# A change to a kernel

A Trainium2 kernel in raw Bass for eight cores. Each change is traced through the code before it is run; then its result is given, and at the end why.

## The inputs

From the reference program:

~~~python
D_MODEL = 1024
BATCH = 2
SEQ = 8192
DEPTH = 1
POOL_WIDTH = D_MODEL // 2
POOL_WINDOWS = (2, 4, 8, 16)
N_POOL_GROUPS = len(POOL_WINDOWS)
POOL_GROUP = POOL_WIDTH // N_POOL_GROUPS
ATTN_WIDTH = D_MODEL // 2
N_HEADS = 4
HEAD_DIM = ATTN_WIDTH // (2 * N_HEADS)
V_DIM = 2 * HEAD_DIM
Q_BLOCK = 128
N_BRANCHES = 2
D_FF = 4 * D_MODEL
IN_WIDTH = POOL_WIDTH + 2 * ATTN_WIDTH + N_HEADS * V_DIM + N_BRANCHES * D_MODEL
EPS = 1e-6
def setup_inputs(seed: int = 0) -> dict:
    key = jax.random.key(seed)
    ks = jax.random.split(key, 20)
    f32 = jnp.float32
    nrm = lambda k, shape, s: (jax.random.normal(k, shape, f32) * s).astype(f32)
    return {
        "x": nrm(ks[0], (BATCH, SEQ, D_MODEL), 1.0),
        "norm1_g": 1.0 + nrm(ks[1], (DEPTH, D_MODEL), 0.05),
        "w_in": nrm(ks[2], (DEPTH, D_MODEL, IN_WIDTH), D_MODEL ** -0.5),
        "gate_b": nrm(ks[3], (DEPTH, N_BRANCHES * D_MODEL), 0.02),
        "pool_w": nrm(ks[4], (DEPTH, N_POOL_GROUPS, POOL_GROUP, POOL_GROUP), POOL_GROUP ** -0.5),
        "pool_scale": 1.0 + nrm(ks[5], (DEPTH, POOL_WIDTH), 0.05),
        "q_norm_g": 1.0 + nrm(ks[6], (DEPTH, HEAD_DIM), 0.05),
        "k_norm_g": 1.0 + nrm(ks[7], (DEPTH, HEAD_DIM), 0.05),
        "lambda_q1": nrm(ks[8], (DEPTH, HEAD_DIM), 0.1),
        "lambda_k1": nrm(ks[9], (DEPTH, HEAD_DIM), 0.1),
        "lambda_q2": nrm(ks[10], (DEPTH, HEAD_DIM), 0.1),
        "lambda_k2": nrm(ks[11], (DEPTH, HEAD_DIM), 0.1),
        "subln_g": 1.0 + nrm(ks[12], (DEPTH, V_DIM), 0.05),
        "w_branch_a": nrm(ks[13], (DEPTH, POOL_WIDTH, D_MODEL), POOL_WIDTH ** -0.5),
        "w_branch_b": nrm(ks[14], (DEPTH, N_HEADS * V_DIM, D_MODEL), (N_HEADS * V_DIM) ** -0.5),
        "w_out": nrm(ks[15], (DEPTH, D_MODEL, D_MODEL), D_MODEL ** -0.5),
        "norm2_g": 1.0 + nrm(ks[16], (DEPTH, D_MODEL), 0.05),
        "w_ff1": nrm(ks[17], (DEPTH, D_MODEL, D_FF), D_MODEL ** -0.5),
        "w_ff2": nrm(ks[18], (DEPTH, D_FF, D_MODEL), D_FF ** -0.5),
    }
~~~

## The kernel

This version passes the check below. Parts that the changes do not touch are left out, as marked.

~~~python
import math
from contextlib import ExitStack
import numpy as np
import concourse.bass as bass
import concourse.mybir as mybir
from concourse.bass_utils import run_bass_kernel_spmd
from concourse.alu_op_type import AluOpType as ALU
F32 = mybir.dt.float32
BF16 = mybir.dt.bfloat16
U8 = mybir.dt.uint8
AF = mybir.ActivationFunctionType
D = 1024
# ... lines 13 to 15 left out
EPS = 1e-6
# ... lines 17 to 20 left out
NG = 16
# ... lines 22 to 35 left out
    def toks(self, off, n, count, name=""):
        first = self.tok(off, n, name)
        more = [Tok(name) for _ in range(count - 1)]
        for t in more:
            t.r = dict(first.r)
            self.regs.append((off, off + n, t))
        return [first] + more
    def tok(self, off, n, name=""):
        new = Tok(name)
        keep = []
        for lo, hi, o in self.regs:
            if lo < off + n and off < hi:
                o.dead = True
                for ins in ([o.w] if o.w is not None else []) + list(o.r.values()):
                    cur = new.r.get(ins.stream)
                    if cur is None or cur.idx < ins.idx:
                        new.r[ins.stream] = ins
                if not (off <= lo and hi <= off + n):
                    keep.append((lo, hi, o))
            else:
                keep.append((lo, hi, o))
        keep.append((off, off + n, new))
        self.regs = keep
        return new
class Ins:
    __slots__ = ("eng", "fn", "waits", "stream", "idx", "signal")
    def __init__(self, eng, fn, stream):
        self.eng = eng
        self.fn = fn
        self.waits = []
        self.stream = stream
        self.idx = None
        self.signal = False
class Prog:
# ... lines 70 to 78 left out
    def emit(self, eng, fn, reads=(), writes=(), stream=None):
# ... lines 80 to 82 left out
        st = self.streams.setdefault(sname, [])
        ins.idx = len(st)
# ... lines 85 to 108 left out
        for sn, d in need.items():
            d.signal = True
            wd[sn] = d.idx
            ins.waits.append(d)
# ... lines 113 to 120 left out
    def finalize(self, nc, sems, final_waits):
        val = {}
        for sname, st in self.streams.items():
# ... lines 124 to 133 left out
        def run(eng):
# ... lines 135 to 141 left out
            for d in final_waits.get(eng, ()):
                e.wait_ge(sems[d.stream], val[id(d)])
        return run
def I(name, *a, **k):
    return lambda e: getattr(e, name)(*a, **k)
# ... lines 147 to 149 left out
    def get(self, n):
        n = (n + 63) // 64 * 64
        for r in self.ranges:
            if r[1] - r[0] >= n:
                o = r[0]
                r[0] += n
                return o
        raise RuntimeError(f"arena OOM for {n}: {self.ranges}")
SCRATCH = 8192
ARENA_BYTES = 212736 + 16384 - SCRATCH
GB = 8256
VS = 130
def build_nc():
    nc = bass.Bass("TRN2", target_bir_lowering=False, dynamic_dma_scratch_size=SCRATCH)
    def din(name, shape):
        return nc.dram_tensor(name, shape, F32, kind="ExternalInput").ap()
# ... lines 166 to 184 left out
    x1s = nc.dram_tensor("x1s", [2048, D], F32, kind="Internal").ap()
    def dbf(name, shape):
        return nc.dram_tensor(name, shape, BF16, kind="Internal").ap()
# ... lines 188 to 193 left out
    hsp = dbf("hsp", [NG * 128, 1024])
    P = Prog()
    M = Mem()
    es = ExitStack()
    with es:
        arena = es.enter_context(nc.sbuf_tensor("arena", [128, ARENA_BYTES], U8))
# ... lines 200 to 206 stand in the diff
        def view(off, shape, dt):
            esz = 4 if dt == F32 else 2
            n = 1
            for d_ in shape:
                n *= d_
            v = arena[:, off:off + n * esz].bitcast(dt)
            if len(shape) == 2:
                return v.rearrange("p (a b) -> p a b", b=shape[1])
            if len(shape) == 1:
                return v
            return v.rearrange("p (a b c) -> p a b c", b=shape[1], c=shape[2])
        def bank(i):
            return psum[:, 512 * i:512 * (i + 1)]
        tb = [Tok(f"bank{i}") for i in range(8)]
# ... lines 221 to 230 left out
        Q0 = A0.get(16384)
        T0 = A0.get(0)
# ... lines 233 to 235 left out
        small = view(o_small, [128], F32)
        biasv = view(o_bias, [NDIST * 16], F32)
        R = [KV0 + 4 * GB * i for i in range(4)]
        t_const = Tok("const"); t_small = Tok("small"); t_bias = Tok("bias"); t_tri = Tok("tri")
        t_g1c = Tok("g1c"); t_lamc = Tok("lamc")
        o_cst = KV0 + 9 * GB
        cstv = view(o_cst, [384], F32)
        t_cst = M.tok(o_cst, 1536, "cst")
        t_warm = Tok("warm")
        P.emit("dve", I("memset", small[:, 92:93], 1.0), writes=[t_warm])
# ... lines 246 to 251 stand in the diff
        KTg = [view(KV0 + g * GB, [4, 512], BF16) for g in range(NG)]
        Vg = [view(KV0 + g * GB + 4096, [4, 4 * VS], BF16) for g in range(NG)]
        QT = [view(Q0 + 4096 * s, [4, 512], BF16) for s in range(4)]
# ... lines 255 to 257 left out
        o_wm = [T0, T0 + 8192, T0 + 16384]
        o_hT = [T0 + 24576, T0 + 32768]
        o_xs = [T0 + 40960 + 4096 * i for i in range(3)]
        o_hb = [T0 + 53248, T0 + 55296]
        o_sq = [T0 + 57344, T0 + 58368, T0 + 68608]
# ... lines 263 to 269 stand in the diff
        t_hT = [M.toks(o, 8192, 4, "hT") for o in o_hT]
        sqs = [view(o, [512], BF16) for o in o_sq]; t_sq = [M.tok(o, 1024, "sq") for o in o_sq]
# ... lines 272 to 274 left out
        t_sc = [Tok(f"sc{i}") for i in range(8)]
# ... lines 276 to 311 left out
        def norm_pieces(srcs):
            NA, NB_ = [], []
# ... lines 314 to 346 left out
        t_hsp = [Tok(f"hsp{g}") for g in range(NG)]
# ... lines 348 to 350 left out
        def proj_pieces(g):
# ... lines 352 to 377 left out
            def v_piece(r):
                def piece():
                    flush_pend(1 if r == 0 else 0)
                    if r == 2:
                        P.emit("sync", I("dma_start", out=hsp[g * 128:(g + 1) * 128, :].rearrange("p (k t) -> p k t", t=128),
                                         in_=hT[:, :, 0:128]), reads=[th[0]], writes=[t_hsp[g]], stream="shs")
                    bi = 5 + r % 2
# ... lines 385 to 391 stand in the diff
                return piece
            def k_piece(h):
                def piece():
                    bi = kqb()
# ... lines 396 to 402 stand in the diff
            def q_piece():
                bi = kqb()
                for h in range(4):
# ... lines 406 to 412 stand in the diff
                def piece():
                    fn()
# ... lines 415 to 426 left out
        t_stg = [[M.tok(o + 8192 * hk, 8192, "stg") for hk in range(2)] for o in stg_off]
        stgv = [view(o, [8, 512], F32) for o in stg_off]
        def load_wm(i, hk):
            P.emit("sync", I("dma_start", out=stgv[i][:, hk * 4:hk * 4 + 4, :],
                             in_=w_qkv[i * 128:(i + 1) * 128, hk * 2048:(hk + 1) * 2048].rearrange("p (k c) -> p k c", c=512)),
                   writes=[t_stg[i][hk]], stream=f"lws{i}{hk}")
        def conv_wm(i, w_, hk, eng, ks=range(4)):
            for kc in [4 * hk + k for k in ks]:
# ... lines 435 to 454 stand in the diff
        lamv = view(o_lam, [256], F32)
        t_lam = M.tok(o_lam, 1024, "lam")
        o_subg = T0 + 69632
        subgv = view(o_subg, [128], F32)
        t_subg = M.tok(o_subg, 512, "subg")
# ... lines 460 to 495 left out
        def both(*fns):
            def f():
                for fn in fns:
                    fn()
            return f
# ... lines 501 to 515 left out
        for g in range(NG):
# ... lines 517 to 519 left out
            if g == 0:
                L1 = pa_ld[-4:]
                A[0] = both(NA[2], A[0], L1[0], L1[1])
                A[1] = both(NA[3], A[1], NB_[2], lambda: conv_wm(1, wk, 0, "act"), lambda: load_wm(2, 0), L1[2])
                A[2] = both(A[2], NB_[3], lambda: conv_wm(1, wk, 1, "dve", (0, 1)), lambda: conv_wm(1, wk, 1, "act", (2, 3)))
                A[5] = both(A[5], L1[3], lambda: load_wm(2, 1))
# ... lines 526 to 533 stand in the diff
                NA, NB_ = N1, B1
                if g == 2 or g == 3:
                    NA = NA + [NH[g - 2]]; NB_ = NB_ + [NHB[g - 2]]
# ... lines 537 to 548 left out
        o_hT3 = T0 + 16384
# ... lines 550 to 553 left out
        NPT = 3
        o_pl = [T0 + 55424, T0 + 56448]
        o_PT = [T0 + 49280 + 2048 * i for i in range(NPT)]
        o_Oev = T0 + 57472
# ... lines 558 to 564 stand in the diff
        on = view(o_on, [4, 128], BF16)
        Oev = view(o_Oev, [4, 2, 129], F32)
# ... lines 567 to 570 left out
        t_t = M.tok(o_t, 2048, "t"); t_o = M.tok(o_o, 2048, "o"); t_on = M.tok(o_on, 1024, "on")
        t_Oev = M.tok(o_Oev, 4160, "Oev")
        t_rz = Tok("rz"); t_ssq = Tok("ssq"); t_rs = Tok("rs")
# ... lines 574 to 598 left out
        T = {}
        def lazy(name, off, n):
# ... lines 601 to 607 stand in the diff
        uT = view(o_uT, [4, 144], F32)
        sb_ = [view(o, [4, 144], F32) for o in o_s]
        pooled_ = [view(o, [512], BF16) for o in o_pl]
        dq = []
        wp = view(o_wp, [4, 128], BF16); gbv = view(o_gb, [16], F32); corrv = view(o_corr, [4, 16], F32)
        ring = [view(o, [4096], BF16) for o in o_ring]
        merged = view(o_merged, [8, 512], BF16)
        xr = [view(o, [512], F32) for o in o_xr]
        t_x1d = [[Tok("x1d") for _ in range(4)] for _ in range(4)]
        wu3 = view(o_gt[0], [8, 512], BF16)
        def load_small():
            T["wp"] = M.tok(o_wp, 1024, "wp")
            P.emit("sync", I("dma_start", out=view(o_wp, [512], BF16), in_=wpb), reads=[t_pcp], writes=[T["wp"]], stream="lsm")
# ... lines 621 to 642 stand in the diff
                       reads=[t_wch[n], t_pcab], writes=[t], stream=f"rg{k}")
            elif kind == "wo":
# ... lines 645 to 665 stand in the diff
        def G(mms, fin, gap=1, pre=None):
            return dict(mms=mms, fin=fin, gap=gap, pre=pre)
        def grp_halo(g):
            st = {}
            def mk(kc):
                def f():
                    if kc == 0:
                        st["b"] = pick()
                    P.emit("pe", I("matmul", bank(st["b"])[:, 0:256], lhsT=wu3[:, kc, g * 128:(g + 1) * 128], rhs=hTh[:, kc, :],
                                   start=(kc == 0), stop=(kc == 7)), reads=[T["wu"], t_hTh], writes=[tb[st["b"]]])
                return f
# ... lines 677 to 680 left out
        def grp_u(s, g, wuv, wtok, after=None):
            st = {}
            def mk(kc):
                def f():
# ... lines 685 to 692 stand in the diff
                t_uT = lazy("uT", o_uT, 2304)
                t_s = [lazy(f"s{i}", o_s[i], 2304) for i in range(2)]
# ... lines 695 to 717 left out
                def pooled():
# ... lines 719 to 721 left out
                    P.emit("dve", I("scalar_tensor_tensor", out=pooled_[g % 2].rearrange("p (b t) -> p b t", t=128), in0=cur[:, :, 16:144],
                                    scalar=1.0 / POOL_W[g], in1=uT[:, :, 16:144], op0=ALU.mult, op1=ALU.subtract),
                           reads=[tcur, t_uT], writes=[t_pl])
# ... lines 725 to 735 stand in the diff
                flush_dq()
# ... lines 737 to 739 left out
            def fin():
                t = lazy("mixed", o_mixed, 4096)
                if inattn[0]:
                    P.emit("dve", I("tensor_scalar", out=mixed[:, g, :], in0=bank(st["b"]), scalar1=small[:, 24 + g:25 + g], scalar2=None,
                                    op0=ALU.mult), reads=[tb[st["b"]], t_small], writes=[t])
# ... lines 745 to 752 stand in the diff
            def mk(kc):
# ... lines 754 to 765 stand in the diff
                P.emit("act", I("activation", out=gts[gi], in_=bank(st["b"]), func=AF.Tanh, scale=0.5,
                                bias=gbv[:, br * 8 + fo:br * 8 + fo + 1]),
# ... lines 768 to 773 left out
        def grp_br(s, fo, br):
            st = {}
            gi = (fo % 2) * 2 + br
            def mk(j):
                def f():
# ... lines 779 to 785 stand in the diff
                    else:
                        rhs, tr = onT[:, s % 2, j * 512:(j + 1) * 512], t_onS[s % 2]
                    P.emit("pe", I("matmul", bank(st["b"]), lhsT=ring[k][:, c0:c0 + 128], rhs=rhs, start=(j == 0), stop=(j == 3)),
                           reads=[T[f"ring{k}"], tr], writes=[tb[st["b"]]])
                return f
            def fin():
                P.emit("dve", I("scalar_tensor_tensor", out=gts[gi], in0=gts[gi], scalar=1.0, in1=bank(st["b"]), op0=ALU.add, op1=ALU.mult),
                       reads=[tb[st["b"]]], writes=[T[f"gt{gi}"]])
                if br == 1:
                    yb_done[s] += 1
# ... lines 796 to 826 stand in the diff
                return f
            def fin():
# ... lines 829 to 842 stand in the diff
            return G([mk(kc) for kc in range(8)], fin)
        def F3(s, after_gates=None):
            out = []
            for fo in range(9):
                if fo < 8:
                    out += [grp_gate(s, fo, 0), grp_gate(s, fo, 1, after_gates if fo == 7 else None)]
                if fo > 0:
                    out += [grp_br(s, fo - 1, 0), grp_br(s, fo - 1, 1)]
            return out
        def F4(s):
# ... lines 853 to 880 stand in the diff
                if cur_g[0] is None:
                    if prio:
                        prio.pop(0)()
                        ready[0] = pe_ns[0] + 850
# ... lines 885 to 892 stand in the diff
                    if cur_g[0]["pre"]:
                        cur_g[0]["pre"]()
                        ready[0] = pe_ns[0] + 850
                        return
                g = cur_g[0]
                g["mms"][cur_g[1]]()
                cur_g[1] += 1
                pe_ns[0] += 216
                budget -= 1
                if cur_g[1] == len(g["mms"]):
                    cur_g[0] = None
                    g["fin"]()
                    ready[0] = pe_ns[0] + (850 if g["gap"] == 1 else 1700)
                    return
        order = [(s, h) for s in (3, 2, 1, 0) for h in range(4)]
        tiles = []
        for idx, (s, h) in enumerate(order):
# ... lines 910 to 926 left out
        NT = len(tiles)
        ptc = [0]
        sc_ = [0]
        def emit_qk(tl):
# ... lines 931 to 942 left out
            c0 = 256 * i0
            bc = bcol(d, r, h)
            rd = [tb[2 * sp + 1]] + ([tb[2 * sp]] if i0 < 2 else [])
            tl["mark"] = Tok("mark")
# ... lines 947 to 957 stand in the diff
            last = tl.get("last", False)
            for i in range(i0, 4):
                g = 4 * s + i - d
                for c in range(2):
                    a = i * 2 + c
                    ob = bank(4 + a // 3)[:, 129 * (a % 3):129 * (a % 3) + 129]
                    P.emit("pe", I("matmul", ob, lhsT=PT[pt][:, a * 128:(a + 1) * 128], rhs=Vg[g][:, r, h * VS:h * VS + 129],
# ... lines 965 to 1010 stand in the diff
            heads_done[s] += 1
            onstate[0] = None
            bi = pick()
            b7 = bank(bi).bitcast(BF16)
            for i in range(4):
                P.emit("pe", I("transpose", out=b7[:, i * 128:(i + 1) * 128], in_=on[:, i, :], identity=ident),
                       reads=[t_on, t_const], writes=[tb[bi]])
            P.emit("dve", I("tensor_copy", out=onT[:, s % 2, h * 512:(h + 1) * 512], in_=b7[:, 0:512]),
                   reads=[tb[bi]], writes=[t_onS[s % 2]])
# ... lines 1020 to 1024 left out
        def load_w(which, q, j):
            tl_, o_, src, tok, sn = ((t_w1, o_w1, w1_b, t_pc1, 0), (t_w2, o_w2, w2_b, t_pc2, 4))[which]
            if tl_[q] is None:
                tl_[q] = M.tok(o_[q], 16384, f"w{which}{q}")
            P.emit("sync", I("dma_start", out=view(o_[q] + j * 4096, [2048], BF16), in_=src[q * 128:(q + 1) * 128, j * 2048:(j + 1) * 2048]),
                   reads=[tok], writes=[tl_[q]], stream=f"lf{sn + q}")
        LAG = 2
        hooks = {}
        def at(i, fn):
            hooks.setdefault(i, []).append(fn)
        starts = [i for i, t_ in enumerate(tiles) if t_.get("first")]
        ends = [i for i, t_ in enumerate(tiles) if t_.get("last")]
        for idx, (s, h) in enumerate(order):
            e = ends[idx]
# ... lines 1039 to 1048 stand in the diff
                at(22 + 12 * n + q, lambda n=n, q=q: fold_mul(n, q))
        assert not early
# ... lines 1051 to 1053 left out
        def prep3():
            load_small()
# ... lines 1056 to 1078 stand in the diff
                for g in first_yb:
                    g["nb"] = ends[eidx] + 18
# ... lines 1081 to 1085 left out
        for q in range(4):
            base = ends[7] if q < 2 else ends[11]
            for j in range(4):
# ... lines 1089 to 1095 stand in the diff
        o_ost = [T0 + 32768, T0 + 63488]
        xn = [view(o, [1024], F32) for o in o_xn]
        hb3 = [view(o, [1024], BF16) for o in o_hb3]
        g2bv = view(o_g2, [1024], F32)
        rl = [view(o, [512], F32) for o in o_rl]
        ost = [view(o, [1024], F32) for o in o_ost]
        o_aT = Q0
# ... lines 1103 to 1108 stand in the diff
        def load_g2():
            T["g2"] = M.tok(o_g2, 4096, "g2")
            P.emit("sync", I("dma_start", out=g2bv, in_=g2b), writes=[T["g2"]], stream="ld_g2")
        def p3b_norm(n, s):
            d = n % 2
            LD, NA, NB_ = [], [], []
            for blk in range(4):
# ... lines 1116 to 1123 left out
                def pa(blk=blk, st=st, ld=ld):
# ... lines 1125 to 1128 left out
                    tx = T[f"xn{kx}"]; th = lazy(f"hb3{k}", o_hb3[k], 2048)
                    g2v, g2k = (g2t, "g2t") if n == 0 else (g2bv, "g2")
                    ss = small[:, 8 + c:9 + c]
                    P.emit("act", I("activation", out=hb3[k], in_=xn[kx], func=AF.Square, accum_out=ss),
                           reads=[tx], writes=[th, t_sc[c]])
# ... lines 1134 to 1141 stand in the diff
                    norm_B(hb3[k], T[f"hb3{k}"], h2Ts[d][:, :, blk * 128:(blk + 1) * 128], [t_h], nb())
                LD.append(ld)
                NA.append(pa)
                NB_.append(pb)
            return LD, NA, NB_
# ... lines 1147 to 1153 stand in the diff
        BUD = {3: 1, 2: 2, 1: 3, 0: 4}
        for i in range(NT):
# ... lines 1156 to 1167 stand in the diff
            if g is None:
                if prio:
# ... lines 1170 to 1174 left out
                    g["pre"]()
            for k in range(cur_g[1], len(g["mms"])):
# ... lines 1177 to 1202 stand in the diff
        finals = {}
        def p3b_comp(n, s):
# ... lines 1205 to 1246 left out
        for n, s in enumerate((3, 2, 1, 0)):
            A = p3b_comp(n, s)
            if n + 1 < 4:
# ... lines 1250 to 1256 stand in the diff
            else:
                for a in A:
# ... lines 1259 to 1305 left out
    blk = np.kron(np.eye(2, dtype=np.float32), np.ones((64, 64), np.float32))
# ... lines 1307 to 1357 left out
~~~

## The check

Each version is built for the chip and then run in the instruction-level simulator with its race detector on. The run must end, and the outputs must be finite and agree with the reference within bounds. A version can fail by a data race, a semaphore race, a deadlock, NaN or inf, wrong values, a read of memory that it has not written, or a refusal by the build. The simulator fills memory that was never written with NaN and refuses most reads of bytes that still belong to an earlier tile.

## Change 1, to the kernel above

~~~diff
--- before.py
+++ after.py
@@ -200,7 +200,7 @@
         psum = es.enter_context(nc.psum_tensor("psum", [128, 4096], F32))
         stream_names = list(ENGS) + ["ld_c0", "ld_c1", "ld_cp", "ldx0", "ldx1", "ldx2", "lws00", "lws01", "lws10", "lws11", "lws20", "lws21", "shs",
                                      "pcab", "pco", "pcp", "pc1", "pc2", "fst0", "fst1", "fwr0", "fwr1", "lxr2", "lxr3", "lsm", "lwu", "lht", "rg0", "rg1", "rg2",
-                                     "lxr0", "lxr1", "ldn0", "ldn1", "ldn2", "ldn3", "sx0", "sx1", "sx2", "sx3", "ldo0", "ldo1",
+                                     "lxr0", "lxr1", "lxr4", "lxr5", "lht0", "ldn0", "ldn1", "ldn2", "ldn3", "sx0", "sx1", "sx2", "sx3", "ldo0", "ldo1",
                                      "so0", "so1", "ld_g2", "ld_g1", "ld_sg"] + [f"lf{i}" for i in range(8)]
         sems = {n: es.enter_context(nc.semaphore(n)) for n in stream_names}
         block = es.enter_context(nc.Block())
@@ -246,6 +246,7 @@
         P.emit("act", I("activation", out=small[:, 93:94], in_=small[:, 92:93], func=AF.Ln), reads=[t_warm], writes=[t_warm])
         def first_consts():
             P.emit("sync", I("dma_start", out=cstv, in_=cst), writes=[t_cst], stream="ld_cp")
+            LD[1]()
             P.emit("sync", I("dma_start", out=small[:, 24:38], in_=smalls), writes=[t_small, t_g1c], stream="ld_c0")
             for i, o_, t_ in ((0, o_ident, t_const), (2, o_blk, t_const), (1, o_tri, t_tri)):
                 P.emit("dve", I("tensor_copy", out=view(o_, [128], BF16), in_=cstv[:, 128 * i:128 * (i + 1)]), reads=[t_cst], writes=[t_])
@@ -263,7 +264,7 @@
         o_lnr = [T0 + 59392, T0 + 61440]
         o_hTh = T0 + 63488
         wv, wk, wq = [view(o, [8, 512], BF16) for o in o_wm]
-        t_wm = [M.tok(o, 8192, "wm") for o in o_wm]
+        t_wm = [M.toks(o, 8192, 8, "wm") for o in o_wm]
         xs = [view(o, [1024], F32) for o in o_xs]; t_xs = [M.tok(o, 4096, "xs") for o in o_xs]
         hbs = [view(o, [1024], BF16) for o in o_hb]; t_hb = [M.tok(o, 2048, "hb") for o in o_hb]
         hTs = [view(o, [8, 512], BF16) for o in o_hT]
@@ -385,7 +386,7 @@
                     for kc in range(8):
                         P.emit("pe", I("matmul", bank(bi), lhsT=hT[:, kc, r * 128:(r + 1) * 128], rhs=wv[:, kc, :],
                                        start=(kc == 0), stop=(kc == 7)),
-                               reads=[t_wm[0], th[r]], writes=[tb[bi]])
+                               reads=[t_wm[0][kc], th[r]], writes=[tb[bi]])
                     P.emit("dve", I("tensor_copy", out=Vg[g][:, r, :].rearrange("p (h e) -> p h e", e=VS)[:, :, 0:128],
                                     in_=bank(bi).rearrange("p (h e) -> p h e", e=128)),
                            reads=[tb[bi]], writes=[t_V[g]])
@@ -396,7 +397,7 @@
                     for kc in range(8):
                         P.emit("pe", I("matmul", bank(bi), lhsT=wk[:, kc, h * 128:(h + 1) * 128], rhs=hT[:, kc, :],
                                        start=(kc == 0), stop=(kc == 7)),
-                               reads=[t_wm[1]] + th, writes=[tb[bi]])
+                               reads=[t_wm[1][kc]] + th, writes=[tb[bi]])
                     flush_pend(1)
                     norm_tail(bi, 37, KTg[g][:, h, :], t_KT[g], bank)
                 return piece
@@ -406,7 +407,7 @@
                     for kc in range(8):
                         P.emit("pe", I("matmul", bank(bi)[:, h * 128:(h + 1) * 128], lhsT=wq[:, kc, h * 128:(h + 1) * 128],
                                        rhs=hT[:, kc, 0:128], start=(kc == 0), stop=(kc == 7)),
-                               reads=[t_wm[2], th[0]], writes=[tb[bi]])
+                               reads=[t_wm[2][kc], th[0]], writes=[tb[bi]])
                 flush_pend(1)
                 norm_tail(bi, 36, QT[g // 4][:, :, (g % 4) * 128:(g % 4 + 1) * 128], t_Q[g // 4], None)
             def cast_piece(fn, last):
@@ -435,20 +436,21 @@
                 sc = small[:, 28 + kc:29 + kc]
                 if eng == "act":
                     P.emit("act", I("activation", out=w_[:, kc, :], in_=stgv[i][:, kc, :], func=AF.Copy, scale=sc),
-                           reads=[t_stg[i][hk], t_g1c], writes=[t_wm[i]])
+                           reads=[t_stg[i][hk], t_g1c], writes=[t_wm[i][kc]])
                 else:
                     P.emit(eng, I("tensor_scalar", out=w_[:, kc, :], in0=stgv[i][:, kc, :], scalar1=sc, scalar2=None, op0=ALU.mult),
-                           reads=[t_stg[i][hk], t_g1c], writes=[t_wm[i]])
+                           reads=[t_stg[i][hk], t_g1c], writes=[t_wm[i][kc]])
         NA, NB_ = norm_pieces(group_srcs(0))
         LD = pa_ld[:4]
         A_first = proj_pieces(0)
         LD[0]()
         first_consts()
-        load_wm(0, 0); LD[1](); load_wm(0, 1); LD[2]()
+        load_wm(0, 0); load_wm(0, 1); LD[2]()
         NA[0](); NB_[0]()
         LD[3](); load_wm(1, 0); load_wm(1, 1)
-        conv_wm(0, wv, 0, "dve")
         NA[1](); NB_[1]()
+        conv_wm(0, wv, 0, "dve", (0, 1))
+        conv_wm(0, wv, 0, "act", (2, 3))
         conv_wm(0, wv, 1, "dve", (0, 1))
         conv_wm(0, wv, 1, "act", (2, 3))
         o_lam = T0 + 67584
@@ -526,8 +528,9 @@
                 first_q = A.pop()
                 A.append(late_consts)
             if g == 1:
-                A[2] = both(A[2], lambda: conv_wm(2, wq, 0, "dve"))
-                A[3] = both(A[3], lambda: conv_wm(2, wq, 1, "dve"), first_q)
+                A[0] = both(A[0], lambda: conv_wm(2, wq, 0, "act"))
+                A[1] = both(A[1], lambda: conv_wm(2, wq, 1, "act"))
+                A[3] = both(A[3], first_q)
             if g == 2:
                 A[0] = both(A[0], lam_calc)
             if g + 1 < NG:
@@ -558,7 +561,7 @@
         o_on = T0 + 62144
         o_ring = [R[3] + 8192 * i for i in range(3)]
         o_merged = R[3] + 24576
-        o_xr = [Q0 + 12288, Q0 + 14336, T0 + 63488, T0 + 65536]
+        o_xr = [Q0 + 12288, Q0 + 14336, T0 + 63488, T0 + 65536, Q0 + 8192, Q0 + 10240]
         onT = view(o_onT, [2, 4 * 512], BF16)
         tmp = view(o_t, [4, 128], F32)
         oo = view(o_o, [4, 128], F32)
@@ -601,7 +604,8 @@
             if name not in T:
                 T[name] = M.tok(off, n, name)
             return T[name]
-        hT3 = view(o_hT3, [8, 512], BF16)
+        o_hTs = {3: o_hT3, 2: o_hT3, 1: o_hT3, 0: R[0] + 24576}
+        hT3 = {k: view(o, [4, 8, 128], BF16) for k, o in o_hTs.items()}
         uh = view(o_uh, [4, 256], F32)
         gts = [view(o, [512], F32) for o in o_gt]
         mixed = view(o_mixed, [4, 512], BF16)
@@ -621,22 +625,24 @@
             for nm, off, n, v_, src in (("gb", o_gb, 64, gbv, gate_b), ("corr", o_corr, 256, view(o_corr, [64], F32), corr)):
                 T[nm] = M.tok(off, n, nm)
                 P.emit("sync", I("dma_start", out=v_, in_=src), writes=[T[nm]], stream="lsm")
+        def half_gb():
             P.emit("dve", I("tensor_scalar", out=gbv, in0=gbv, scalar1=0.5, scalar2=None, op0=ALU.mult),
                    reads=[T["gb"]], writes=[T["gb"]])
         def load_wu3():
             T["wu"] = M.tok(o_gt[0], 8192, "wu3")
             P.emit("sync", I("dma_start", out=view(o_gt[0], [4096], BF16), in_=wub), reads=[t_wub], writes=[T["wu"]], stream="lwu")
+        def hkey(s):
+            return "hT0" if s == 0 else "hT3"
         def load_hT(s):
-            th = lazy("hT3", o_hT3, 8192)
+            assert s > 0 or not inattn[0]
+            th = lazy(hkey(s), o_hTs[s], 8192)
             for b in range(4):
                 g = 4 * s + b
-                P.emit("sync", I("dma_start", out=hT3[:, :, b * 128:(b + 1) * 128],
-                                 in_=hsp[g * 128:(g + 1) * 128, :].rearrange("p (k t) -> p k t", t=128)),
-                       reads=[t_hsp[g]], writes=[th], stream="lht")
-        ringc = [0]
-        def ring_load(kind, n=0):
-            k = ringc[0] % 3
-            ringc[0] += 1
+                P.emit("sync", I("dma_start", out=view(o_hTs[s] + 2048 * b, [1024], BF16), in_=hsp[g * 128:(g + 1) * 128, :]),
+                       reads=[t_hsp[g]], writes=[th], stream="lht0" if s == 0 else "lht")
+        slot_of = {}
+        def ring_load(k, kind, n, s):
+            slot_of[(kind, n, s)] = k
             t = lazy(f"ring{k}", o_ring[k], 8192)
             if kind == "fo":
                 P.emit("sync", I("dma_start", out=ring[k][:, 0:3072], in_=wch[n * 128:(n + 1) * 128, :]),
@@ -645,21 +651,13 @@
                 P.emit("sync", I("dma_start", out=ring[k], in_=wob[n * 128:(n + 1) * 128, :]), reads=[t_pco], writes=[t], stream=f"rg{k}")
             else:
                 P.emit("sync", I("dma_start", out=ring[k], in_=wub), reads=[t_wub], writes=[t], stream=f"rg{k}")
-            return k
         seq = []
         for s in (3, 2, 1, 0):
-            seq += [("fo", n) for n in range(8)]
-            seq += [("wo", 0), ("wu", 0), ("wo", 1)] if s > 0 else [("wo", 0), ("wo", 1)]
-        seqi = [0]
-        def ring_next():
-            if seqi[0] < len(seq):
-                ring_load(*seq[seqi[0]])
-                seqi[0] += 1
-        use = [0]
-        def ring_use():
-            k = use[0] % 3
-            use[0] += 1
-            return k
+            seq += [("fo", n, s) for n in range(8)]
+            seq += [("wu", 0, s), ("wo", 0, s), ("wo", 1, s)] if s > 0 else [("wo", 0, s), ("wo", 1, s)]
+        def ring_next(k):
+            if seq:
+                ring_load(k, *seq.pop(0))
         inattn = [True]
         def pick():
             return 7 if inattn[0] else nb()
@@ -685,8 +683,8 @@
                     if kc == 0:
                         st["b"] = pick()
                     w_ = wuv()
-                    P.emit("pe", I("matmul", bank(st["b"]), lhsT=w_[:, kc, g * 128:(g + 1) * 128], rhs=hT3[:, kc, :],
-                                   start=(kc == 0), stop=(kc == 7)), reads=[wtok(), T["hT3"]], writes=[tb[st["b"]]])
+                    P.emit("pe", I("matmul", bank(st["b"]), lhsT=w_[:, kc, g * 128:(g + 1) * 128], rhs=hT3[s][:, :, kc, :],
+                                   start=(kc == 0), stop=(kc == 7)), reads=[wtok(), T[hkey(s)]], writes=[tb[st["b"]]])
                 return f
             def fin():
                 flush_dq()
@@ -725,11 +723,15 @@
                 dq.append(pooled)
                 if after:
                     after()
-            return G([mk(kc) for kc in range(8)], fin)
+            g_ = G([mk(kc) for kc in range(8)], fin)
+            g_["chain"] = True
+            return g_
         def flush_dq(n=99):
             while dq and n > 0:
                 dq.pop(0)()
                 n -= 1
+                if not dq:
+                    dq_t[0] = tile_no[0]
         def grp_pm(g):
             st = {}
             def f():
@@ -745,8 +747,9 @@
                 else:
                     P.emit("act", I("activation", out=mixed[:, g, :], in_=bank(st["b"]), func=AF.Copy, scale=small[:, 24 + g:25 + g]),
                            reads=[tb[st["b"]], t_small], writes=[t])
-            return G([f], fin)
-        rfo = {}
+            g_ = G([f], fin)
+            g_["chain"] = True
+            return g_
         def grp_gate(s, fo, br, after=None):
             st = {}
             gi = (fo % 2) * 2 + br
@@ -754,12 +757,10 @@
                 def f():
                     if kc == 0:
                         st["b"] = pick()
-                        if br == 0:
-                            rfo[(s, fo)] = ring_use()
-                    k = rfo[(s, fo)]
+                    k = slot_of[("fo", fo, s)]
                     c0 = kc * 256 + br * 128
-                    P.emit("pe", I("matmul", bank(st["b"]), lhsT=ring[k][:, c0:c0 + 128], rhs=hT3[:, kc, :],
-                                   start=(kc == 0), stop=(kc == 7)), reads=[T[f"ring{k}"], T["hT3"]], writes=[tb[st["b"]]])
+                    P.emit("pe", I("matmul", bank(st["b"]), lhsT=ring[k][:, c0:c0 + 128], rhs=hT3[s][:, :, kc, :],
+                                   start=(kc == 0), stop=(kc == 7)), reads=[T[f"ring{k}"], T[hkey(s)]], writes=[tb[st["b"]]])
                 return f
             def fin():
                 t = lazy(f"gt{gi}", o_gt[gi], 2048)
@@ -779,7 +780,7 @@
                     if j == 0:
                         st["b"] = pick()
                         assert br == 0 or heads_done[s] == 4
-                    k = rfo[(s, fo)]
+                    k = slot_of[("fo", fo, s)]
                     c0 = 2048 + br * 512 + j * 128
                     if br == 0:
                         rhs, tr = mixed[:, j, :], T["mixed"]
@@ -796,31 +797,30 @@
                     t = lazy("merged", o_merged, 8192)
                     P.emit("dve", I("tensor_tensor", out=merged[:, fo, :], in0=gts[gi - 1], in1=gts[gi], op=ALU.add),
                            reads=[T[f"gt{gi - 1}"], T[f"gt{gi}"]], writes=[t])
-                    ring_next()
+                    ring_next(slot_of[("fo", fo, s)])
             g_ = G([mk(j) for j in range(4)], fin)
             g_["yb"] = br == 1
             return g_
         xrc = [0]
         outq = [(s, hf, blk) for s in (3, 2, 1, 0) for hf in range(2) for blk in range(4)]
+        def xk(n):
+            return n % 4 if n < 8 else (n - 8) % 6
         def load_xr(n):
             if n >= len(outq):
                 return
             s, hf, blk = outq[n]
-            k = n % 4
+            k = xk(n)
             t = lazy(f"xr{k}", o_xr[k], 2048)
             g = 4 * s + blk
             P.emit("sync", I("dma_start", out=xr[k], in_=xkv[g * 512:g * 512 + 128, hf * 512:(hf + 1) * 512]),
                    writes=[t], stream=f"lxr{k}")
-        rwo = {}
         def grp_out(s, hf, blk, after=None):
             st = {}
             def mk(kc):
                 def f():
                     if kc == 0:
                         st["b"] = pick()
-                        if blk == 0 and (s, hf) not in rwo:
-                            rwo[(s, hf)] = ring_use()
-                    k = rwo[(s, hf)]
+                    k = slot_of[("wo", hf, s)]
                     P.emit("pe", I("matmul", bank(st["b"]), lhsT=merged[:, kc, blk * 128:(blk + 1) * 128],
                                    rhs=ring[k][:, kc * 512:(kc + 1) * 512], start=(kc == 0), stop=(kc == 7)),
                            reads=[T[f"ring{k}"], T["merged"]], writes=[tb[st["b"]]])
@@ -829,14 +829,14 @@
                 n = xrc[0]
                 xrc[0] += 1
                 assert outq[n] == (s, hf, blk)
-                k = n % 4
+                k = xk(n)
                 P.emit("dve", I("scalar_tensor_tensor", out=xr[k], in0=bank(st["b"]), scalar=0.5, in1=xr[k], op0=ALU.mult, op1=ALU.add),
                        reads=[tb[st["b"]]], writes=[T[f"xr{k}"]])
                 r0 = s * 512 + blk * 128
-                P.emit("sync", I("dma_start", out=x1s[r0:r0 + 128, hf * 512:(hf + 1) * 512], in_=xr[k]),
+                P.emit("pool", I("dma_start", out=x1s[r0:r0 + 128, hf * 512:(hf + 1) * 512], in_=xr[k]),
                        reads=[T[f"xr{k}"]], writes=[t_x1d[s][blk]], stream=f"sx{s}")
                 if blk == 3:
-                    ring_next()
+                    ring_next(slot_of[("wo", hf, s)])
                 load_xr(n + 4)
                 if after:
                     after()
@@ -853,28 +853,22 @@
             o = {(hf, b): grp_out(s, hf, b) for hf in range(2) for b in range(4)}
             if s == 0:
                 return [o[(hf, b)] for hf in range(2) for b in range(4)]
-            cur = {}
             def wuv():
-                return ring[cur["k"]].rearrange("p (k c) -> p k c", c=512)
+                return ring[slot_of[("wu", 0, s)]].rearrange("p (k c) -> p k c", c=512)
             def wtok():
-                return T[f"ring{cur['k']}"]
-            us = [grp_u(s - 1, g, wuv, wtok, ring_next if g == 3 else None) for g in range(4)]
-            u0 = us[0]["mms"][0]
-            def first_u():
-                cur["k"] = ring_use()
-                u0()
-            us[0]["mms"][0] = first_u
+                return T[f"ring{slot_of[('wu', 0, s)]}"]
+            us = [grp_u(s - 1, g, wuv, wtok, (lambda: ring_next(slot_of[("wu", 0, s)])) if g == 3 else None) for g in range(4)]
             oo_ = [o[(hf, b)] for hf in range(2) for b in range(4)]
             p_ = [grp_pm(g) for g in range(4)]
-            return [oo_[0], us[0], oo_[1], oo_[2], us[1], p_[0], oo_[3], oo_[4], us[2], p_[1], oo_[5], oo_[6], us[3], p_[2], oo_[7], p_[3]]
+            return [us[0], oo_[0], oo_[1], us[1], p_[0], oo_[2], oo_[3], us[2], p_[1], oo_[4], oo_[5], us[3], p_[2], oo_[6], oo_[7], p_[3]]
         fq = []
         prio = []
+        dq_t = [0]
         cur_g = [None, 0]
         pe_ns = [0.0]
         ready = [0.0]
         tile_no = [0]
         def pump(budget):
-            flush_dq(1)
             if pe_ns[0] < ready[0]:
                 return
             while budget > 0:
@@ -885,8 +879,7 @@
                         return
                     if not fq or fq[0].get("nb", 0) > tile_no[0]:
                         return
-                    if fq[0].get("rest", 0) > 0:
-                        fq[0]["rest"] -= 1
+                    if fq[0].get("chain") and (dq or tile_no[0] < dq_t[0] + 2):
                         return
                     cur_g[0] = fq.pop(0)
                     cur_g[1] = 0
@@ -947,11 +940,13 @@
             P.emit("act", I("activation", out=PT[pt][:, c0:1024], in_=psum[:, 1024 * sp + c0:1024 * (sp + 1)],
                             func=AF.Exp, scale=SCALE, bias=biasv[:, bc:bc + 1]),
                    reads=rd + [t_bias], writes=[t_PT[pt], tl["mark"]])
-            if d == 0 and r == 0:
+            tl["pt"] = pt
+        def emit_tri(tl):
+            if tl["d"] == 0 and tl["r"] == 0:
+                pt = tl["pt"]
                 pv = PT[pt].rearrange("p (a t) -> p a t", t=128)
                 P.emit("dve", I("tensor_tensor", out=pv, in0=pv, in1=tri.unsqueeze(1).broadcast_to([128, 8, 128]), op=ALU.mult),
                        reads=[t_PT[pt], t_tri], writes=[t_PT[pt]])
-            tl["pt"] = pt
         def emit_pv(tl):
             s, h, d, r, i0 = tl["s"], tl["h"], tl["d"], tl["r"], tl["i0"]
             pt = tl["pt"]
@@ -965,46 +960,58 @@
                                    start=(a in tl["st"]), stop=last, skip_group_check=True),
                            reads=[t_V[g], t_PT[pt]], writes=[tb[4 + a // 3]])
         def fin1(idx):
+            assert not fnq
             for b_, lo, n in ((4, 0, 387), (5, 387, 387), (6, 774, 258)):
                 P.emit("dve", I("tensor_copy", out=Oflat[:, lo:lo + n], in_=bank(b_)[:, 0:n]),
                        reads=[tb[b_]], writes=[t_Oev])
-        def fin1b(idx):
+        def head_end(idx, s, h):
             k = idx % 2
             rz = small[:, 56 + 8 * k:64 + 8 * k].rearrange("p (i c) -> p i c", c=2)
-            P.emit("dve", I("reciprocal", out=rz, in_=Oev[:, :, :, 128]), reads=[t_Oev], writes=[t_rz])
-            P.emit("dve", I("tensor_scalar", out=rz[:, :, 1], in0=rz[:, :, 1], scalar1=small[:, 3:4], scalar2=None, op0=ALU.mult),
-                   reads=[t_rz, t_lamc], writes=[t_rz])
-            for i in range(4):
-                P.emit("dve", I("tensor_scalar", out=tmp[:, i, :], in0=Oev[:, i, 0, 0:128], scalar1=rz[:, i, 0:1],
-                                scalar2=None, op0=ALU.mult), reads=[t_Oev, t_rz], writes=[t_t])
-        def fin1c(idx):
-            k = idx % 2
-            rz = small[:, 56 + 8 * k:64 + 8 * k].rearrange("p (i c) -> p i c", c=2)
-            for i in range(4):
-                P.emit("dve", I("scalar_tensor_tensor", out=oo[:, i, :], in0=Oev[:, i, 1, 0:128], scalar=rz[:, i, 1:2],
-                                in1=tmp[:, i, :], op0=ALU.mult, op1=ALU.add), reads=[t_Oev, t_rz, t_t], writes=[t_o])
-        def fin1d(idx):
-            for i in range(4):
-                P.emit("dve", I("scalar_tensor_tensor", out=tmp[:, 0, :], in0=oo[:, i, :], scalar=1.0, in1=oo[:, i, :],
+            rs = small[:, 80:84]
+            def wide(v):
+                return v.unsqueeze(2).broadcast_to([128, 4, 128])
+            def q1():
+                P.emit("dve", I("reciprocal", out=rz, in_=Oev[:, :, :, 128]), reads=[t_Oev], writes=[t_rz])
+                P.emit("dve", I("tensor_scalar", out=rz[:, :, 1], in0=rz[:, :, 1], scalar1=small[:, 3:4], scalar2=None, op0=ALU.mult),
+                       reads=[t_rz, t_lamc], writes=[t_rz])
+            def q2():
+                P.emit("dve", I("tensor_tensor", out=tmp, in0=Oev[:, :, 0, 0:128], in1=wide(rz[:, :, 0]), op=ALU.mult),
+                       reads=[t_Oev, t_rz], writes=[t_t])
+            def q3():
+                P.emit("dve", I("tensor_tensor", out=oo, in0=Oev[:, :, 1, 0:128], in1=wide(rz[:, :, 1]), op=ALU.mult),
+                       reads=[t_Oev, t_rz], writes=[t_o])
+            def q4():
+                P.emit("dve", I("tensor_tensor", out=oo, in0=tmp, in1=oo, op=ALU.add), reads=[t_t], writes=[t_o])
+            def q5(i):
+                P.emit("dve", I("scalar_tensor_tensor", out=tmp[:, i, :], in0=oo[:, i, :], scalar=1.0, in1=oo[:, i, :],
                                 op0=ALU.mult, op1=ALU.mult, accum_out=small[:, 72 + i:73 + i]),
                        reads=[t_o], writes=[t_t, t_ssq])
-        def fin1e(idx):
-            rs = small[:, 80:84]
-            if idx < 3:
-                P.emit("act", I("activation", out=rs, in_=small[:, 72:76], func=AF.Ln, scale=1.0 / 128, bias=EPS),
-                       reads=[t_ssq], writes=[t_rs])
-                P.emit("act", I("activation", out=rs, in_=rs, func=AF.Exp, scale=-0.5), reads=[t_rs], writes=[t_rs])
-            else:
+            def q7():
                 P.emit("dve", I("tensor_scalar", out=rs, in0=small[:, 72:76], scalar1=1.0 / 128, scalar2=EPS, op0=ALU.mult, op1=ALU.add),
                        reads=[t_ssq], writes=[t_rs])
                 P.emit("pool", I("tensor_tensor", out=rs, in0=rs, in1=mhalf, op=ALU.pow), reads=[t_rs, t_small], writes=[t_rs])
+            def q9():
+                assert onstate[0] is None
+                onstate[0] = idx
+                P.emit("dve", I("tensor_tensor", out=oo, in0=oo, in1=wide(rs), op=ALU.mult), reads=[t_rs], writes=[t_o])
+            def q10():
+                P.emit("dve", I("tensor_tensor", out=on, in0=oo, in1=subgv.unsqueeze(1).broadcast_to([128, 4, 128]), op=ALU.mult),
+                       reads=[t_o, t_subg], writes=[t_on])
+            def nop():
+                pass
+            return [q1, q2, q3, q4, lambda: (q5(0), q5(1)), lambda: (q5(2), q5(3)), q7, nop, nop, q9, q10,
+                    lambda: prio.append(lambda: fin3(idx, s, h))]
+        fnq = []
+        turn = [0]
+        def lazy_step():
+            turn[0] += 1
+            if dq and (turn[0] % 2 or not fnq):
+                flush_dq(1)
+                if tile_no[0] < 560:
+                    return
+            if fnq:
+                fnq.pop(0)()
         onstate = [None]
-        def fin2(idx):
-            assert onstate[0] is None
-            onstate[0] = idx
-            for i in range(4):
-                P.emit("dve", I("scalar_tensor_tensor", out=on[:, i, :], in0=oo[:, i, :], scalar=small[:, 80 + i:81 + i], in1=subgv,
-                                op0=ALU.mult, op1=ALU.mult), reads=[t_o, t_rs, t_subg], writes=[t_on])
         def fin3(idx, s, h):
             assert onstate[0] == idx
             assert s > 1 or yb_done[s + 2] == 8
@@ -1039,10 +1046,7 @@
             at(e, lambda idx=idx: fin1(idx))
             if idx + 1 < len(order):
                 at(starts[idx] + 3, lambda idx=idx: make_qz(idx + 1, *order[idx + 1]))
-                offs = (1, 4, 7, 11, 14, 16) if idx < 11 else (1, 3, 5, 8, 10, 12)
-                for off, fn in zip(offs, (fin1b, fin1c, fin1d, fin1e, fin2)):
-                    at(e + off, lambda idx=idx, fn=fn: fn(idx))
-                at(e + offs[5], lambda idx=idx, s=s, h=h: prio.append(lambda: fin3(idx, s, h)))
+            at(e, lambda idx=idx, s=s, h=h: fnq.extend(head_end(idx, s, h)))
         for n in range(10):
             at(2 + 12 * n, lambda n=n: fold_load(n))
             for q in range(4):
@@ -1056,23 +1060,23 @@
             load_wu3()
             load_hT(3)
         at(136, prep3)
+        at(200, half_gb)
         def phase3():
             fq.extend([grp_halo(g) for g in range(4)])
             u = [grp_u(3, g, lambda: wu3, lambda: T["wu"]) for g in range(4)]
             pm = [grp_pm(g) for g in range(4)]
-            pm[3]["rest"] = 8
             fq.extend([u[0], u[1], pm[0], u[2], pm[1], u[3], pm[2], pm[3]])
         at(146, phase3)
         def start_ring():
-            for _ in range(3):
-                ring_next()
+            for k in range(3):
+                ring_next(k)
             for n in range(4):
                 load_xr(n)
         at(ends[3], start_ring)
         def all_work():
             last_pm = None
             for s, eidx in ((3, 3), (2, 7), (1, 11), (0, 15)):
-                f3 = F3(s, (lambda s=s: load_hT(s - 1)) if s > 0 else None)
+                f3 = F3(s, (lambda s=s: load_hT(s - 1)) if s > 1 else None)
                 if last_pm:
                     f3 = f3[:4] + [last_pm] + f3[4:]
                 first_yb = [g for g in f3 if g.get("yb")]
@@ -1089,7 +1093,7 @@
                 at(base + 3 + ((q % 2) * 4 + j) * 5, lambda q=q, j=j: load_w(0, q, j))
         o_h2T = [T0 + 49280, T0 + 16384]
         h2Ts = [view(o, [8, 512], BF16) for o in o_h2T]
-        o_xn = [T0 + 45184, T0 + 24576, Q0 + 4096, Q0 + 8192]
+        o_xn = [T0 + 45184, T0 + 24576, Q0 + 4096, R[0] + 16384]
         o_hb3 = [T0 + 57472, T0 + 59520, T0 + 45184, T0 + 47232]
         o_g2 = T0 + 36864
         o_rl = [T0 + 28672, T0 + 30720]
@@ -1103,6 +1107,8 @@
         aT = view(o_aT, [32, 512], BF16)
         hbc = [0]
         g2t = view(Q0, [1024], F32)
+        def nop():
+            pass
         def load_g2t():
             T["g2t"] = M.tok(Q0, 4096, "g2t")
             P.emit("sync", I("dma_start", out=g2t, in_=g2b), writes=[T["g2t"]], stream="ld_g2")
@@ -1134,8 +1140,14 @@
                     P.emit("dve", I("tensor_scalar", out=ss, in0=ss, scalar1=1.0 / D, scalar2=EPS, op0=ALU.mult, op1=ALU.add),
                            reads=[t_sc[c]], writes=[t_sc[c]])
                     P.emit("pool", I("tensor_tensor", out=ss, in0=ss, in1=mhalf[:, 0:1], op=ALU.pow), reads=[t_sc[c], t_small], writes=[t_sc[c]])
-                    P.emit("dve", I("scalar_tensor_tensor", out=hb3[k], in0=xn[kx], scalar=ss, in1=g2v, op0=ALU.mult, op1=ALU.mult),
-                           reads=[tx, t_sc[c], T[g2k]], writes=[th])
+                    def scale():
+                        P.emit("dve", I("scalar_tensor_tensor", out=hb3[k], in0=xn[kx], scalar=ss, in1=g2v, op0=ALU.mult, op1=ALU.mult),
+                               reads=[tx, t_sc[c], T[g2k]], writes=[th])
+                    if n == 0:
+                        fnq.append(nop)
+                        fnq.append(scale)
+                    else:
+                        scale()
                 def pb(blk=blk, st=st):
                     k = st["x"]
                     t_h = lazy(f"h2T{d}", o_h2T[d], 8192)
@@ -1147,7 +1159,6 @@
         LD2, NA2, NB2 = p3b_norm(0, 3)
         at(starts[15] + 2, load_g2t)
         at(starts[13], LD2[0])
-        at(starts[13] + 1, LD2[1])
         qp = 0
         for _ in range(LAG):
             emit_qk(tiles[qp]); qp += 1
@@ -1156,12 +1167,15 @@
             if qp < NT:
                 emit_qk(tiles[qp]); qp += 1
             emit_pv(tiles[i])
+            if i + 1 < NT:
+                emit_tri(tiles[i + 1])
             for fn in hooks.get(i, ()):
                 fn()
             pe_ns[0] += 223 * (4 - tiles[i]["i0"])
             tile_no[0] = i
             if i < NT - 1:
-                pump(BUD[tiles[i]["s"]])
+                pump(BUD[tiles[i]["s"]] + (4 if tiles[i].get("last") else 0))
+                lazy_step()
         LASTIDX = len(order) - 1
         def drain_one():
             g = cur_g[0]
@@ -1177,26 +1191,31 @@
                 g["mms"][k]()
             cur_g[0] = None
             g["fin"]()
+            last_dve[0] = not (g.get("chain") or g["gap"] == 2)
+        last_dve = [False]
         if cur_g[0] is not None:
             drain_one()
         inattn[0] = False
         cnt = 0
-        sched = {1: [lambda: fin1b(LASTIDX)], 3: [lambda: fin1c(LASTIDX)], 5: [lambda: fin1d(LASTIDX)], 6: [lambda: fin1e(LASTIDX)],
-                 8: [lambda: fin2(LASTIDX)], 10: [lambda: prio.append(lambda: fin3(LASTIDX, 0, 3))], 12: [NA2[0], LD2[2]], 15: [NA2[1], LD2[3]]}
-        for i in range(8):
-            sched.setdefault(6 + 5 * i, []).append(lambda i=i: load_w(1, i // 4, i % 4))
-        ahead = {33: NB2[0], 31: NA2[2], 29: NB2[1], 27: NA2[3], 25: NB2[2], 21: NB2[3]}
+        load_hT(0)
+        sched = {1: [LD2[1]], 13: [NA2[0], LD2[2]], 17: [NA2[1], LD2[3]]}
+        for i in range(4):
+            sched.setdefault(6 + 5 * i, []).append(lambda i=i: load_w(1, 0, i))
+        ahead = {33: NB2[0], 32: NA2[2], 28: NB2[1], 27: NA2[3], 22: load_g2, 20: NB2[2], 8: NB2[3]}
         while fq or prio:
             drain_one()
-            flush_dq(2)
+            n_lazy = 1 if last_dve[0] else 2
+            for _ in range(n_lazy):
+                lazy_step()
             cnt += 1
             for fn in sched.pop(cnt, ()):
                 fn()
             fn = ahead.pop(len(fq), None)
             if fn and not prio:
+                if fn in (NB2[0], NB2[1], NB2[2], NB2[3]):
+                    assert not fnq
                 fn()
-        assert not sched and not ahead
-        load_g2()
+        assert not sched and not ahead and not fnq and not dq
         t_aT = [M.tok(o_aT + 1024 * i, 1024, "aT") for i in range(32)]
         t_rl = [M.tok(o, 2048, "rl") for o in o_rl]
         t_ost = [M.tok(o, 4096, "ost") for o in o_ost]
@@ -1250,7 +1269,7 @@
                 LD_, NA, NB_ = p3b_norm(n + 1, 3 - n - 1)
                 if n == 0:
                     LD_[0](); LD_[1]()
-                    for q in (2, 3):
+                    for q in (1, 2, 3):
                         for j in range(4):
                             load_w(1, q, j)
                 sched_AB(A, NA, NB_, [0, 1, 2, 3], [2, 3, 4, 5])
~~~

### Trace

1. The hunks, in order.
 - Streams: adds semaphores lxr4, lxr5, lht0.
 - `first_consts` calls `LD[1]()`.
 - `t_wm` becomes 8 tokens per weight; the V, K, Q matmuls and `conv_wm` index them by kc.
 - The first-weight conversions move behind `NA[1]`; the wq conversions go to ACT, into A[0] and A[1] of g=1.
 - `o_xr` gains Q0+8192 and Q0+10240.
 - `hT3` becomes a dict of [4,8,128] views, with s=0 at R[0]+24576.
 - `half_gb` is split out to tile 200.
 - The ring uses `slot_of` and frees named slots; F4 is reordered.
 - x1s stores move to pool; xr uses 6 slots from n=8.
 - `rest` becomes `chain` with `dq_t`.
 - `emit_tri` is split from `emit_qk`.
 - The head end becomes the queue `fnq`, run by `lazy_step`.
 - xn[3] moves to R[0]+16384; the tail schedule changes; w2 q=1 loads later.

2. Weight tokens. `toks` gives each of the 8 tokens the first token's `r` and registers all over the full 8192 bytes, so a later `M.tok` over that range collects every one. `conv_wm` writes `t_wm[i][kc]` and the matmul at kc reads the same index. For wv, hk=0 covers kc 0 to 3 (DVE 0,1; ACT 2,3) and hk=1 covers 4 to 7. All are written before `A_first` runs.

3. wq. Does `first_q` run before its conversions? `load_wm(2,0)` and `load_wm(2,1)` run in g=0; conversions run in A[0] and A[1] of g=1; `first_q` runs in A[3]. Order holds. `LD[1]()` inside `first_consts` is reached after `LD = pa_ld[:4]`, and the old call is removed.

4. Ring. Start: fo0, fo1, fo2 in slots 0, 1, 2. yb of fo n reloads its own slot: n=0 gives fo3 in slot 0, n=5 gives wu in slot 2, n=6 gives wo0 in slot 0, n=7 gives wo1 in slot 1. In F4, oo_[3] frees wo0 for the next fo0, us[3] frees wu for fo1, oo_[7] frees wo1 for fo2. For s=0, fo5 gives wo0, fo6 wo1, and fo7 finds `seq` empty. Each `ring_next` is in the `fin` of the slot's last reader, and the load writes the same ring token, so PE reads come first.

5. hT. The store is `p (k t)`, 1024 elements per row; the load is contiguous into 2048 bytes per block; the view [4,8,128] indexed `[:, :, kc, :]` gives 4 x 128 = 512 columns in block order. The rhs has three dimensions against a flat bank; partitions come from dim 0 and later dims are element steps, as the Trainium skill's SBUF page states.

6. Can F4(1), now led by us[0], read `T["hT0"]` before `load_hT(0)`? That load is after the attention loop. The first yb of F3(1) is held to ends[11]+18, so 46 of the 64 s=0 tiles remain. About 26 groups follow, each with a gap of at least 850 ns. For s=0 a tile adds 223*(4-i0), with i0 = 0 to 3, about 557 ns on average. A gate also takes two pumps at budget 4. Twelve gates at more than 2.7 tiles each plus fourteen branch groups at about 1.9 exceed 46. F4(1) therefore starts in the tail, after the load.

7. R[0]. hT0 takes 24576 to 32768, xn[3] 16384 to 20480. w2 q=0 alone loads in the tail; q=1 is moved behind LD_[1], when F3(0) has finished. `o_w1` and `o_w2` are left out, but the move of q=1 agrees with w2[1] lying in that half. `M.tok` carries the waits.

8. xr slots. n=12 and 13 use slots 4 and 5, in QT[2]. `load_xr(12)` follows the out group n=8 of s=2, whose branch asserts `heads_done[s] == 4`. The stores on pool share sx{s}. `load_xr(n+4)` for n=10 takes slot 0 ((14-8)%6=0), last used by n=8, while stores 9 and 10 may be in flight. The Trainium skill's DMA page warns that a shared semaphore can be filled by a later DMA. Whether `emit` then waits on the needed store's count or a later one is in left-out lines 85 to 108. The existing `shs` reads already use one stream for several stores, with `t_hsp[12]` read while stores 13 to 15 have been emitted. The risk stays open but not shown. A store before the load is tracked by the xr token in any case.

9. Head end. `fin1` asserts `not fnq`. Twelve entries are queued per head. With s=0 a head has 16 tiles and from tile 560 each `lazy_step` takes an fnq item even when it also takes a dq item, so 12 of 16 suffice. For s=1 a head has 32 tiles; even at alternate turns 12 need 24. The rz tokens link q1 to q3; q3 writes `oo`, q4 reads `tmp` and rewrites `oo`, q5 reads `oo`. `rs` goes through DVE then pool under `t_rs`. The broadcasts have a zero step on inputs only. `onstate` is cleared by fin3, which precedes the next q9 by more than ten tiles.

10. Tail. The last head's 12 items drain by cnt 12; `NA2[0]` at 13 appends nop and scale. With F3(0) and F4(0) at 40 groups and F4(1) at 16 behind the rest of F3(1), length 33 comes at cnt 23 or later, so fnq is empty at NB2[0]. NA2[2] at 32 and NB2[1] at 28 leave four turns; 27 and 20 leave seven. `load_g2` at 22 takes T0+36864; the neighbours `o_mixed` and `o_gt` are left out.

11. `emit_tri`. The loop calls `emit_tri(tiles[i + 1])` after `emit_pv(tiles[i])`, so tiles 1 to NT-1 are masked before their PV. The printed prologue has only `emit_qk`, so tile 0 gets no call. If tiles[0] has d=0 and r=0, the diagonal of s=3, h=0 loses its mask. The tile order is in left-out lines 910 to 926. The per-tile set `tl["st"]` would serve an order in which d descends, and then tile 0 is off the diagonal. In the other order about 64 extra keys among some 7000 enter one head for 512 rows, a finite error.

12. `half_gb` at 200 follows the load at 136 and precedes the ring start at ends[3]=255, so gates see halved bias.

13. Weighing: the strongest doubt is the missing mask on tile 0, which would show as wrong values, then the shared sx count. Neither is established by printed lines. The riskiest new access is hT0 in the dead KV region, closed by `load_hT(0)` after the loop through `M.tok`. The forecast is a pass, with wrong values the main alternative.

Verdict before the run: it passes the check (chance of passing: 62 in 100).

### Result

The version failed with a semaphore race.

~~~text
SemaphoreRace: Pool (I-4496) increments semaphore 147:sx3 from 16 to 32 and is not ordered after SP (I-431)'s wait for it >= 16, which can be met by Pool (I-4494) (incremented it to 16) and also by this update: on hardware the wait may pass after either.
~~~

## Trying a fix

SP I-431 waits for `sx3` >= 16. This is likely `load_xr(4)`, which refills slot 0 once store 0 (Pool I-4494, 0 to 16) has read it. Pool I-4496, store 1 (16 to 32), uses the same semaphore. It follows its own DVE result, but neither that wait nor store 0's completion, so its increment could satisfy the wait. On `sync`, the refill's wait stood between the stores; moving the stores to `pool` removed that order. Step 8 doubted the shared count but left it open. A repair must order each next increment after the counted store. Naming the stream by slot `k` does so: store, SP refill, DVE update, next store of that slot. All x1s stores share this one line; six slots need `sx4` and `sx5`. Pool issue is kept.

~~~diff
--- before.py
+++ after.py
@@ -201,5 +201,5 @@
         stream_names = list(ENGS) + ["ld_c0", "ld_c1", "ld_cp", "ldx0", "ldx1", "ldx2", "lws00", "lws01", "lws10", "lws11", "lws20", "lws21", "shs",
                                      "pcab", "pco", "pcp", "pc1", "pc2", "fst0", "fst1", "fwr0", "fwr1", "lxr2", "lxr3", "lsm", "lwu", "lht", "rg0", "rg1", "rg2",
-                                     "lxr0", "lxr1", "lxr4", "lxr5", "lht0", "ldn0", "ldn1", "ldn2", "ldn3", "sx0", "sx1", "sx2", "sx3", "ldo0", "ldo1",
+                                     "lxr0", "lxr1", "lxr4", "lxr5", "lht0", "ldn0", "ldn1", "ldn2", "ldn3", "sx0", "sx1", "sx2", "sx3", "sx4", "sx5", "ldo0", "ldo1",
                                      "so0", "so1", "ld_g2", "ld_g1", "ld_sg"] + [f"lf{i}" for i in range(8)]
         sems = {n: es.enter_context(nc.semaphore(n)) for n in stream_names}
@@ -835,5 +835,5 @@
                 r0 = s * 512 + blk * 128
                 P.emit("pool", I("dma_start", out=x1s[r0:r0 + 128, hf * 512:(hf + 1) * 512], in_=xr[k]),
-                       reads=[T[f"xr{k}"]], writes=[t_x1d[s][blk]], stream=f"sx{s}")
+                       reads=[T[f"xr{k}"]], writes=[t_x1d[s][blk]], stream=f"sx{k}")
                 if blk == 3:
                     ring_next(slot_of[("wo", hf, s)])
~~~

Each slot has at most one store in flight, and its refill waits for that store, so the next increment of `sx{k}` follows the counted one. The two halves of an x1s block can now use different semaphores, as with stores 8 and 12; the shared `t_x1d` token should make the second wait for the first. Two semaphores are added. The main remaining risk is a second fault hidden by this one, such as the unmasked tile 0. A pass is more likely. Chance of passing: 77 in 100.

The patched version gave wrong values.

~~~text
output 0 (2, 8192, 1024): relative error 3.295e-01 (under 2e-2 is asked for); farthest at (0, 7067, 242): -4.3983869552612305 for 3.8629813194274902
~~~

### A second try, on top of the first

The semaphore race is gone; wrong values, which it hid, now show. In the tail, change 1 makes `NA2[0]` queue `nop` and `scale` in `fnq`, but `sched` calls `LD2[2]` in the same step, and `LD2[3]` likewise after `NA2[1]`. The n=0 loads likely alternate between `xn[2]` and `xn[3]`. The refill is then emitted before `scale` reads `xn[kx]`, so the statistics come from one block and the data from the block two later. Row 7067 lies in 512-row group 13: s=3, block 1. Two wrong blocks of 16 give about sqrt(1/8) = 0.35 if errors there match the output's size, against 0.33. Each refill must follow its block's `scale`; queueing it in `fnq` ensures that and keeps the deferral. `NA2[2]` and `NA2[3]` have no refill beside them.

~~~diff
--- before.py
+++ after.py
@@ -1199,5 +1199,5 @@
         cnt = 0
         load_hT(0)
-        sched = {1: [LD2[1]], 13: [NA2[0], LD2[2]], 17: [NA2[1], LD2[3]]}
+        sched = {1: [LD2[1]], 13: [NA2[0], lambda: fnq.append(LD2[2])], 17: [NA2[1], lambda: fnq.append(LD2[3])]}
         for i in range(4):
             sched.setdefault(6 + 5 * i, []).append(lambda i=i: load_w(1, 0, i))
~~~

The queue is first in, first out: after step 13 it emits `nop`, `scale`, `LD2[2]` by step 16, and after step 17 the second set by step 20. At least 56 groups remain when the tail starts, so length 33, where `NB2[0]` asserts an empty queue, comes no earlier than step 23. Both loads still precede `NA2[2]`. What remains is the possibly unmasked tile 0, or a reuse in unprinted lines; a pass is likely. Chance of passing: 87 in 100.

The patched version passed the check.

The run confirms the two orders together, with the mended store still issued from `pool`; it was not run on a chip. The patch cures both faults and gives up the early issue of `LD2[2]` and `LD2[3]`. "A repair must order each next increment after the counted store" is too strict: order after SP's wait would also do. The alternation of `xn[2]` and `xn[3]` guesses at left-out lines; the passing run shows only that emitting the two loads behind `scale` cures the values.

## Why change 1 failed

The first rule is the Trainium skill's, from its DMA page: with two DMAs in flight on one semaphore, early engine increments of the second can fill the count. Before the change SP issued the first store, the waiting load and the second store in that order, so the wait had passed before the second store was issued. On a chip the load could then overwrite slot 0 while store 0 still reads it, putting wrong data in x1s (not run).

The second rule concerns emission. Tokens order instructions as they are emitted, so a read put off in a queue has no protection against a load emitted before it: the read waits for the new data and takes it. Before the change `NA2[0]` emitted its scaling itself, ahead of `LD2[2]`, and the load waited for that read.

The trace in hindsight. Step 8 reached the first fault and let it go: "The stores on pool share sx{s}" and "The risk stays open but not shown". It even stated the skill's warning, then deferred to lines of `emit` and took `shs` as a precedent. The `shs` stores are issued by SP; that is not the case of Pool stores against an SP wait.

The printed lines were enough. `xk(0)` and `xk(4)` are both 0, so `load_xr(4)` has to wait for store 0, while store 1 uses slot 1 and a different queue from the load. Step 8 tried n=10 and asked which count `emit` picks, where the question was what holds the next increment back. "A store before the load is tracked by the xr token in any case" took tracking for a sound wait. Step 13's "Neither is established by printed lines" is therefore false for the shared sx count, and it ranked another doubt first.

Step 10 passed over the second fault. It noted that `NA2[0]` "appends nop and scale" and checked that `fnq` is empty at `NB2[0]`, but did not ask whether `LD2[2]`, emitted at once beside it, rewrites an `xn` slot that `scale` has yet to read. The wrong values that step 13 feared did come, though not from its cause: step 11's doubt about an unmasked tile 0 was not a fault that the check found, as the patched version leaves `emit_tri` and its calls unchanged and passes.

To carry over. When DMAs that share a semaphore move to another issuing engine, find each wait on that semaphore and check what now holds the next increment behind that wait or behind the increments that it counts; the old queue's program order may have been the only thing. When a read is put off into a queue, check that each rewrite of its source is emitted after it.
